# A change to a kernel

A Trainium2 kernel in raw Bass. Each change is traced through the code before it is run; then its result is given, and at the end why.

## The inputs

From the reference program:

~~~python
D_MODEL = 1024
BATCH = 1
SEQ = 1024
DEPTH = 2
N_META = 16
CONV_CH = 512
CONV_K = 31
ATT_HEADS = 8
HEAD_DIM = 64
ATT_WIDTH = ATT_HEADS * HEAD_DIM
IDX_HEADS = 8
IDX_DIM = 64
TOPK_MAX = 256
Q_BLOCK = 128
ROPE_THETA = 10000.0
AB_SPLIT_WIDTHS = (CONV_CH, CONV_CH, ATT_WIDTH, ATT_WIDTH, ATT_WIDTH, IDX_HEADS * IDX_DIM, IDX_DIM, IDX_HEADS)
RNN_WIDTH = 1280
RNN_BLOCKS = 10
RNN_BLOCK_W = RNN_WIDTH // RNN_BLOCKS
RNN_CONV_K = 4
RG_C = 8.0
N_GROUPS = 4
EXPERTS_PER_GROUP = 8
N_EXPERTS = N_GROUPS * EXPERTS_PER_GROUP
TOP_K_INNER = 2
D_EXPERT = 512
EXPERT_BLOCK = 128
LN_EPS = 1e-5
DN_ALPHA = (2 * DEPTH) ** 0.25
DN_BETA = (8 * DEPTH) ** -0.25
N_EVEN = (DEPTH + 1) // 2
N_ODD = DEPTH // 2
kernel_name = 'hybrid_conv_dsa_rglru_hmoe'
~~~

The reference program's inputs, by name, type and shape:

~~~text
x: float32 [1, 1024, 1024]
meta_tokens: float32 [16, 1024]
ab_w_in: float32 [1, 1024, 3144]
ab_conv_w: float32 [1, 31, 512]
ab_conv_b: float32 [1, 512]
ab_ln_g: float32 [1, 512]
ab_ln_b: float32 [1, 512]
ab_w_out: float32 [1, 1024, 1024]
c_w_in: float32 [1, 1024, 2560]
c_conv_w: float32 [1, 4, 1280]
c_conv_b: float32 [1, 1280]
c_gate_a_w: float32 [1, 10, 128, 128]
c_gate_a_b: float32 [1, 1280]
c_gate_x_w: float32 [1, 10, 128, 128]
c_gate_x_b: float32 [1, 1280]
c_lambda: float32 [1, 1280]
c_w_out: float32 [1, 1280, 1024]
moe_router_group_w: float32 [2, 1024, 4]
moe_router_group_b: float32 [2, 4]
moe_router_expert_w: float32 [2, 1024, 32]
moe_router_expert_b: float32 [2, 32]
moe_w_gate: float32 [2, 32, 1024, 512]
moe_w_up: float32 [2, 32, 1024, 512]
moe_w_down: float32 [2, 32, 512, 1024]
ln_mix_g: float32 [2, 1024]
ln_mix_b: float32 [2, 1024]
ln_ffn_g: float32 [2, 1024]
ln_ffn_b: float32 [2, 1024]
~~~

## The kernel

This version passes the check below. Parts that the changes do not touch are left out, as marked.

~~~python
from contextlib import ExitStack
import numpy as np
import concourse.bass as bass
from concourse import mybir
ALU = mybir.AluOpType
ACT = mybir.ActivationFunctionType
F32 = mybir.dt.float32
F32R = mybir.dt.float32r
BF16 = mybir.dt.bfloat16
I32 = mybir.dt.int32
U32 = mybir.dt.uint32
X = mybir.AxisListType.X
P = 128
D = 1024
KC = D // P
META = 16
SEQ = 1024
T = META + SEQ
TP = 1044
TC = TP // 3
NB = 1 + SEQ // P
CONV_CH, CONV_K = 512, 31
CT = CONV_CH // P
HEADS, HD = 8, 64
TOPK = 256
RNN = 1280
RT = RNN // P
# ... lines 28 to 32 left out
MAXB = -(-(2 * T + NE * (P - 1)) // P)
# ... lines 34 to 38 left out
EARLY_GATES = 2
PAIRS = INDEX_PAIRS + GLU_PAIRS + 4
ROT_PAIRS = PAIRS - GLU_PAIRS
ROT_QI, ROT_KI, ROT_Q, ROT_K = 0, 2, 3, 5
KEY_BITS = 32
# ... lines 44 to 54 stand in the diff
C_ROW = C_IB + MAXB
C_META = C_ROW + 1
# ... lines 57 to 71 left out
class Chain:
    def __init__(self, eng, sem, base=0):
        self.eng, self.sem, self.base, self.n = eng, sem, base, 0
    def link(self, ins):
        self.n += 1
        ins.then_inc(self.sem, 1)
        self.eng.wait_ge(self.sem, self.base + self.n)
class Ctx:
    inner = []
    def __init__(self, nc, part=False):
        self.nc, self.part, self.stack, self.sems = nc, part, ExitStack(), []
# ... lines 83 to 86 left out
    def __exit__(self, *a):
        done = self.stack.__exit__(*a)
# ... lines 89 to 95 left out
    def sb(self, name, shape, dtype=F32, side=None):
        return self.stack.enter_context(self.nc.sbuf_tensor(name, shape, dtype, side=side))
    def ps(self, name, shape):
        return self.stack.enter_context(self.nc.psum_tensor(name, shape, F32))
    def sem(self, name):
        self.sems.append(self.nc.alloc_semaphore(name))
        return self.sems[-1]
# ... lines 103 to 106 left out
def project_pairs(nc, name, hT_hi, hT_lo, w_d, pair0, loops, act_step, step, last_step, steps, store, extra,
                  weights, beside, beside_act, prefetch, behind_act, behind_pool):
    with Ctx(nc) as c:
        raw, w_hi, w_lo = weights
        stages = c.sb(name + "_stage", [P, 2, 2, TP])
        tmp = extra(c)
        ps = [c.ps(name + f"_ps{s}", [P, 3, 512]) for s in range(2)]
        w_loaded = [c.sem(name + f"_w_loaded{s}") for s in range(2)]
        hi_done = [c.sem(name + f"_hi{s}") for s in range(2)]
        lo_done = [c.sem(name + f"_lo{s}") for s in range(2)]
# ... lines 117 to 119 left out
        chain = c.sem(name + "_chain")
# ... lines 121 to 170 left out
        def lows_and_steps(eng):
# ... lines 172 to 175 left out
            def work(kind, p, steps0):
# ... lines 177 to 181 left out
                if kind == 0:
                    eng.wait_ge(stored, p * STORE_INC + STORE_INC)
                ch = Chain(eng, chain, steps0)
                step(eng, ch, kind, stages[:, p % 2, :, :], tmp, p, next_low).then_inc(used, 1)
                assert ch.n == steps[kind]
            eng.sem_inc(used, 1)
            for s in range(2):
                eng.sem_inc(lo_done[s], 1)
# ... lines 190 to 202 left out
        def _(dve):
# ... lines 204 to 206 left out
            last_step(dve, stages[:, (n_pairs - 1) % 2, 0, :], ps[1][:, :, 0:TC], n_pairs - 1).then_inc(finished, 1)
            dve.wait_ge(finished, 1)
        @block.tensor
        def _(pe):
            with pe.Fori(0, n_pairs) as p:
                for s in range(2):
                    pe.wait_ge(lo_done[s], p + 1)
                    pe.wait_ge(taken[s], p + 1)
                    for j in range(3):
                        for k in range(KC):
                            a, m = slice(k * P, (k + 1) * P), slice(j * TC, (j + 1) * TC)
# ... lines 218 to 223 stand in the diff
    def store(eng, t, r, stored):
        for h4 in range(4):
            eng.dma_start(rot_d[bass.ds(r + rot0, 1), h4, :, :, :].rearrange("a h p n -> (a p) h n"),
                          t["ro"][32 * h4:32 * h4 + 32, :, :]).then_inc(stored, 16)
    def act_step(act, kind, stage, ps, s, p):
        fn = ACT.Sigmoid if kind and s == 0 else ACT.Copy
# ... lines 230 to 237 stand in the diff
        ch.link(eng.tensor_tensor(u[:, 1, :], stage[:, 1, :], sin, ALU.mult))
        ch.link(eng.tensor_tensor(ro[:, 0, :], u[:, 0, :], u[:, 1, :], ALU.subtract))
        between()
        eng.tensor_tensor(u[:, 0, :], stage[:, 0, :], sin, ALU.mult)
# ... lines 242 to 249 stand in the diff
PICKED = [b for b in range(NB) if WIDTH[b] > TOPK]
NPICK = len(PICKED)
# ... lines 252 to 263 left out
def index_and_gates(nc, hT_d, hT_hi, hT_lo, w_d, cs, cos_d, sin_d, small, const, logits, rot_d, stage, score, qi, glu, weights, relu_out):
# ... lines 265 to 272 left out
    with Ctx(nc) as c:
        raw, w_hi, w_lo = weights
        ki_hi, ki_lo = c.sb("ki_hi", [P, TP], F32R), c.sb("ki_lo", [P, TP], F32R)
        wi, tail = c.sb("wi", [P, NB, HEADS]), c.sb("ix_tail", [P, HEADS, TAIL])
        bank = c.ps("ix_banks", [P, 8, 512])
# ... lines 278 to 282 left out
        h_hi_done, h_lo_done, w_hi_done, w_lo_done, tile_mm, taken, turned, stored, cs_loaded, small_loaded, zeroed, chain = (
# ... lines 284 to 424 left out
        def _(dve):
# ... lines 426 to 430 left out
            def h_low(k):
                dve.wait_ge(h_hi_done, k + 1)
                dve.tensor_tensor(hT_lo[:, k, :], h_raw[:, k % RAW, :], hT_hi[:, k, :].bitcast(F32), ALU.subtract).then_inc(h_lo_done, 1)
# ... lines 434 to 444 left out
            def q_low(h):
                dve.wait_ge(q_loaded[h // 2], 32)
                dve.tensor_copy(qi[0:64, h, :], qi[0:64, h, :].bitcast(F32)).then_inc(q_copied, 1)
                dve.wait_ge(q_hi_done, h + 1)
# ... lines 449 to 456 stand in the diff
            w_low(0)
            h_low(0)
# ... lines 459 to 476 left out
            dve.tensor_tensor(ki_lo[:], k_raw[:], ki_hi[:].bitcast(F32), ALU.subtract).then_inc(ki_lo_done, 1)
# ... lines 478 to 587 left out
class Keys:
    STEPS = 3
# ... lines 590 to 592 left out
    def in_psum(self, c):
        ps = c.ps("key_ps", [P, 512])
# ... lines 595 to 636 left out
    def count_on_act(self, act, i, step, act_counted, score, junk):
        act.wait_ge(step, i * self.STEPS + (self.BEFORE + 1))
        for b in ON_ACT:
            n = PICKED.index(b)
            at = sum(WIDTH[m] for m in ON_ACT if m < b)
            act.activation(junk[:, at:at + WIDTH[b]], score[:, AT[b]:AT[b] + WIDTH[b]], ACT.Sign, scale=-1.0,
                           bias=self.cand[:, n:n + 1].bitcast(F32), accum_out=self.cnt[:, n:n + 1].bitcast(F32)).then_inc(act_counted, 1)
# ... lines 644 to 646 left out
def project_v(nc, const, hT_hi, hT_lo, raw, loaded, first_chunk, v, score, keys, glu, glu_d, load_first):
    W = HEADS * HD
    with Ctx(nc) as c:
        own_hi, own_lo = c.sb("wv_hi", [P, KC - 1, W], F32R), c.sb("wv_lo", [P, KC - 1, W], F32R)
        hi, lo = ([one] + [own[:, k, :] for k in range(KC - 1)] for one, own in zip(first_chunk, (own_hi, own_lo)))
        z_, eq_, cum_ = c.sb("vs_z", [P, 2, T]), c.sb("vs_eq", [P, T]), c.sb("vs_cum", [P, T])
        masked = c.sb("masked", [P, 1])
# ... lines 654 to 660 stand in the diff
        def halves(b, odd):
            n = toks(b)
            src = ps[b % VB][0:n, :].rearrange("p (t o d) -> p t o d", o=2, d=HD)[:, :, odd, :]
# ... lines 664 to 666 left out
        def row(n):
            b = PICKED[n]
            return b, WIDTH[b], score[:, AT[b]:AT[b] + WIDTH[b]]
# ... lines 670 to 680 stand in the diff
            sp.wait_ge(glu_in, 16 * PH)
        @block.gpsimd
        def _(pool):
            pool.memset(v[:, 0, :, :].bitcast(F32), 0.0).then_inc(v_zero, 1)
# ... lines 685 to 690 stand in the diff
                m, n = slice(tok0(b), tok0(b) + toks(b)), toks(b)
                return mm3(pe, ps[b % VB][0:n, :], (hT_hi[:, k, m], hT_lo[:, k, m]), (hi[k], lo[k]), k == 0, k == KC - 1)
# ... lines 693 to 705 left out
        def _(act):
            def take(b):
# ... lines 708 to 710 left out
                for odd in range(2):
                    src, own, _ = halves(b, odd)
                    act.activation(own, src, ACT.Copy).then_inc(v_hi_done, 1)
# ... lines 714 to 719 left out
            def mask(n):
# ... lines 721 to 723 left out
                act.activation(s, z_[:, n % 2, 0:w], ACT.Identity, bias=masked[:], scale=-NEG).then_inc(mask_done, 1)
# ... lines 725 to 739 left out
        def _(dve):
            ch = Chain(dve, chain)
            def lows(b):
                for odd in range(2):
                    src, own, other = halves(b, odd)
                    dve.wait_ge(v_hi_done, 2 * b + 2)
                    dve.tensor_tensor(other, src, own.bitcast(F32), ALU.subtract).then_inc(v_lo_done, 1)
# ... lines 747 to 773 left out
ORDER = (0, 8, 1, 7, 2, 6, 3, 5, 4)
STEPS = [(h, b) for h in range(HEADS) for b in ORDER]
N = len(STEPS)
PAIR_END = 2 * NB
GROUP = 4
def key_groups(b):
    return [range(j, min(j + GROUP, b + 1)) for j in range(0, b + 1, GROUP)]
AHEAD, EARLY_GROUPS, DEN_AFTER = 3, 2, 2
def group_order():
    at, norm_at, k = [None] * N, [], 0
# ... lines 784 to 793 left out
def denominator_at(n):
    t, g = divmod(n + 1 - DEN_AFTER - PAIR_END, PAIR_END)
    return [(t, g)] if t >= 0 and g < 3 else []
# ... lines 797 to 813 stand in the diff
                sp.dma_start(raw[p0:p0 + 64, j, :], head_rows(rot_d, row, (h, 1))[:, 0, :]).then_inc(loaded, 16)
# ... lines 815 to 824 stand in the diff
        sm, pr = d.sb("sm", [P, 2, T]), d.sb("pr", [P, 2, T])
        pT = d.sb("pT", [P, 2, NB, 2, P], F32R)
        o_low = d.sb("o_low", [P, 2, 2, P])
# ... lines 828 to 836 stand in the diff
        s_ps = d.ps("s_ps", [P, 3 * 512])
        t_ps = [d.ps(f"t_ps{i}", [P, 512]) for i in range(2)]
        o_ps = [d.ps(f"o_ps{i}", [P, 512]) for i in range(2)]
        c_ps = d.ps("c_ps", [P, 512])
        hi0_done, hi_done, lo_done = d.sem("qk_hi0"), d.sem("qk_hi"), d.sem("qk_lo")
# ... lines 842 to 854 stand in the diff
            return o_ps[u % 2][:].rearrange("p (i a q) -> p i a q", i=2, a=2)
        def place(n):
            u = UNITS[UNIT_OF[n]]
            return 0 if len(u) == 1 else int(STEPS[n][1] == max(STEPS[m][1] for m in u))
# ... lines 859 to 861 left out
        def groups(n, early):
            part = slice(0, EARLY_GROUPS) if early else slice(EARLY_GROUPS, None)
            return list(enumerate(key_groups(STEPS[n][1]), at[n]))[part]
        def every(row):
            return row[:].rearrange("p (a n) -> p a n", a=1).broadcast_to([P, W4, NPH])
        block = d.block()
# ... lines 868 to 889 stand in the diff
                sp.dma_start(aT[:, t, :], a_d[P * t:P * (t + 1), :, :].rearrange("c r n -> c (r n)")).then_inc(a_loaded, 16)
            sp.wait_ge(loaded, 64 * HEADS)
            sp.wait_ge(a_loaded, 16 * CT)
        @block.gpsimd
        def _(pool):
            def split(h, part):
                s, j = h % 2, part // 2
                hi, lo, rows = ((qs, qs, slice(64, P)), (k_hi, k_lo, slice(0, P)))[j]
                if part == 0:
                    pool.wait_ge(loaded, 64 * (h + 1))
                    if h >= 2:
                        pool.wait_ge(s_mm, (h - 1) * NB)
                if part % 2 == 0:
                    pool.tensor_scalar(hi[:, s, :], raw[:, j, :], 1.0, None, ALU.mult).then_inc(hi_done, 1)
                else:
                    pool.wait_ge(hi_done, 2 * (h - 1) + j + 1)
# ... lines 906 to 938 stand in the diff
            pool.wait_ge(out_lo, ahead.split)
        @block.tensor
        def _(pe):
# ... lines 942 to 969 stand in the diff
                pe.wait_ge(sq_done, t + 1)
                if t == 0:
                    pe.wait_ge(mean_done, 1)
                for i in range(W4):
                    last = pe.matmul(c_ps[:, 0:NPH], phase, spare[:, t % 2, i, :], start=t == 0 and i == 0, stop=t == CT - 1 and i == W4 - 1)
# ... lines 975 to 995 left out
            def values(n):
                h, b = STEPS[n]
                q, u = toks(b), UNIT_OF[n]
                pe.wait_ge(t_free, at[n] + len(key_groups(b)))
# ... lines 1000 to 1005 left out
            def denominators(t, g):
                k, js = norm_at[t][g], key_groups(NB - 1)[g]
                pe.wait_ge(rden_done, t + 1)
                pe.wait_ge(t_free, k - 1)
                for j in js:
                    a, q = (j % GROUP) * P, toks(j)
# ... lines 1012 to 1018 stand in the diff
            turned(0, True)
            turned(0, False)
            for n in range(N + 3 * DEN_AFTER):
                m = FIRST_TAPS + n * (TAPS_A + TAPS_B)
                if n + AHEAD < N:
                    scores(n + AHEAD)
                taps(range(min(m, TAPS), min(m + TAPS_A, TAPS)))
                if n + 1 < N:
                    turned(n + 1, True)
                taps(range(min(m + TAPS_A, TAPS), min(m + TAPS_A + TAPS_B, TAPS)))
                if n + 1 < N:
                    turned(n + 1, False)
                if n < N:
                    values(n)
                for t, g in denominator_at(n):
                    denominators(t, g)
                if MEAN_AT <= n < MEAN_AT + MEAN_STEPS:
                    means(range((n - MEAN_AT) * CG // MEAN_STEPS, (n + 1 - MEAN_AT) * CG // MEAN_STEPS))
                if VAR_AT <= n < VAR_AT + CT:
# ... lines 1038 to 1059 stand in the diff
                t = n - CENTRE_AT - 1
                if 0 <= t < CT:
                    act.wait_ge(cen_done, t + 1)
                    if t >= 2:
                        act.wait_ge(var_mm, t - 1)
                    act.activation(spare[:, t % 2, :, :], tile(t), ACT.Square).then_inc(sq_done, 1)
# ... lines 1066 to 1069 left out
                if 0 <= t < CT:
                    act.wait_ge(normed, t + 1)
                    act.wait_ge(halved, 1)
                    if t >= 2:
# ... lines 1074 to 1080 stand in the diff
                q, w = toks(b), WIDTH[b]
                act.wait_ge(s_read, n + 1)
                if n >= 2:
                    act.wait_ge(t_mm, at[n - 2] + len(key_groups(STEPS[n - 2][1])))
                act.activation(pr[0:q, n % 2, 0:w], sm[0:q, n % 2, 0:w], ACT.Exp, bias=nmx[0:q, n % 2:n % 2 + 1],
                               scale=-1.0, accum_out=den[0:q, b, h:h + 1]).then_inc(exp_done, 1)
            def p_high(n, early):
# ... lines 1088 to 1090 left out
                for k, js in groups(n, early):
                    act.wait_ge(t_mm, k + 1)
                    rows = key_rows(n)
                    src = t_ps[k % 2][0:rows, 0:len(js) * P].rearrange("p (j q) -> p j q", q=P)[:, :, 0:q]
                    act.activation(pT[0:rows, n % 2, js[0]:js[-1] + 1, 0, 0:q], src, ACT.Copy).then_inc(p_hi_done, 1)
            def o_lows(u):
                h, (m, q, _) = STEPS[UNITS[u][0]][0], rows_of(u)
                own, other = ((slice(0, HD), slice(HD, P)), (slice(HD, P), slice(0, HD)))[h % 2]
                act.wait_ge(pv_mm, UNITS[u][-1] + 1)
# ... lines 1100 to 1116 stand in the diff
            p_high(0, False)
            for n in range(N + 1):
# ... lines 1119 to 1128 left out
        def _(dve):
# ... lines 1130 to 1137 left out
            def p_low(n, early):
# ... lines 1139 to 1141 left out
                for k, js in groups(n, early):
                    dve.wait_ge(p_hi_done, turned_before[n] + k - at[n] + 1)
                    rows = key_rows(n)
                    src = t_ps[k % 2][0:rows, 0:len(js) * P].rearrange("p (j q) -> p j q", q=P)[:, :, 0:q]
                    two = pT[0:rows, n % 2, js[0]:js[-1] + 1, :, 0:q]
                    dve.tensor_tensor(two[:, :, 1, :], src, two[:, :, 0, :].bitcast(F32), ALU.subtract).then_inc(t_free, 1)
# ... lines 1148 to 1173 left out
            def beside(n):
                t = n - CENTRE_AT
                if 0 <= t < CT:
                    dve.wait_ge(mean_done, 1)
                    dve.tensor_tensor(tile(t), tile(t), every(mean), ALU.subtract).then_inc(cen_done, 1)
                if n == VAR_AT + CT:
                    dve.wait_ge(var_mm, CT)
                    dve.tensor_scalar(std, c_ps[:, 0:NPH], 1.0 / CONV_CH, EPS, ALU.mult, ALU.add).then_inc(eps_done, 1)
# ... lines 1182 to 1186 left out
                if 0 <= t < CT:
                    dve.tensor_tensor(tile(t), tile(t), every(mean), ALU.mult).then_inc(normed, 1)
                t = n - OUT_AT
# ... lines 1190 to 1201 stand in the diff
            dve.wait_ge(hi0_done, 1)
            dve.tensor_tensor(qs[64:P, 0, :], raw[64:P, 0, :], qs[64:P, 0, :].bitcast(F32), ALU.subtract).then_inc(lo_done, 1)
            dve.wait_ge(hi0_done, 2)
            dve.tensor_tensor(k_lo[:, 0, :], raw[:, 1, :], k_hi[:, 0, :].bitcast(F32), ALU.subtract).then_inc(lo_done, 1)
# ... lines 1206 to 1245 left out
        self.both, self.run = (c.sb("pick_" + n, [P, NB, NE], BF16, side=RIGHT) for n in ("both", "run"))
# ... lines 1247 to 1278 left out
        last = pe.matmul(out, self.tri[:, 0, :], self.both[:, b, :], start=True, stop=b == first)
# ... lines 1280 to 1283 left out
        sel, at, at_i = work
# ... lines 1285 to 1301 left out
class Ahead:
    def __init__(self, c, name, raw, homes, split):
        self.raw, self.homes, self.split = raw, homes, split
        self.loaded = [c.sem(name + f"_wl{k}") for k in range(len(raw))]
# ... lines 1306 to 1308 left out
    def split_all(self, pool, hi_done, lo_done):
        for k in range(self.split):
            hi, lo = self.homes[k]
            pool.wait_ge(self.loaded[k], 16)
            pool.tensor_scalar(hi, self.raw[k], 1.0, None, ALU.mult).then_inc(hi_done, 1)
            pool.wait_ge(hi_done, k + 1)
            pool.tensor_tensor(lo, self.raw[k], hi.bitcast(F32), ALU.subtract).then_inc(lo_done, 1)
def mix_out(nc, name, const, srcs, w_d, resid_d, gb_d, wr_d, rb_d, h_d, sum_d, logits, picks, first, ahead, first_parts, scratch=None):
# ... lines 1317 to 1324 left out
        at = next(at for at, (_, _, ks, _) in enumerate(src_tiles) if starts[i] < ks.stop)
# ... lines 1326 to 1335 left out
    with Ctx(nc) as c:
        S, H, A = ahead.split, len(ahead.homes), len(ahead.raw)
        own_raw = c.sb(name + "_raw", [P, RAW - A, D]) if A < RAW else None
        raw = [ahead.raw[k] if k < A else own_raw[:, k - A, :] for k in range(RAW)]
# ... lines 1340 to 1349 left out
        loaded = ahead.loaded + [c.sem(name + f"_wl{s}") for s in range(A, RAW)]
# ... lines 1351 to 1356 left out
        w_hi_done, w_lo_done, x_hi_done, x_lo_done, mm, normed, t_mm, t_taken, l_mm, l_done, chain, res_used = (
# ... lines 1358 to 1361 left out
        N = len(blocks)
# ... lines 1363 to 1541 left out
        self.bank = bank
# ... lines 1543 to 1560 left out
class Sums:
    def __init__(self, c, name, raw, sum_d, gb_d, first, out0):
        self.raw, self.sum_d, self.gb_d, self.out0 = raw, sum_d, gb_d, out0
        self.blocks = list(range(first, NB))
        self.gains_loaded = c.sem(name + "gbl")
        self.loaded = [c.sem(name + f"xl{n}") for n in range(len(self.blocks))]
    def rows(self, n):
# ... lines 1568 to 1578 left out
def experts(nc, name, const, picks, h_d, sum_d, wg_d, wu_d, wd_d, first, raw, sums, rest=None):
# ... lines 1580 to 1583 left out
    with Ctx(nc) as c:
# ... lines 1585 to 1610 left out
        gates, is_g, by_slot = t3("_gates", 2), c.sb(name + "_isg", [P, 2, NB, MAXB]), c.sb(name + "_bys", [P, MAXB])
# ... lines 1612 to 1615 left out
        bank = c.ps(name + "banks", [P, 8, 512]) if rest is None else rest.bank
# ... lines 1617 to 1620 left out
        lo_done = [c.sem(name + f"_lo{i}") for i in range(NCH)]
        chain, act_sem, count_mm, rank_mm, rank_read, placed, hot_b, slots_mm, blk_done, blk_mm, listed, indexed, hot_g, by_slot_mm, by_slot_done = (
            c.sem(name + n) for n in ("_c", "_a", "_cm", "_m", "_rr", "_pld", "_hb", "_sm", "_bd", "_bm", "_ls", "_in", "_hg", "_bym", "_byd"))
# ... lines 1624 to 2098 left out
        self.raw, self.w_hi, self.w_lo = raw, hi, lo
        self.bank = c.ps("odd_banks", [P, 8, 512])
        self.ps = [self.bank[:, 3 * s:3 * s + 3, :] for s in range(2)]
        self.w_loaded = [c.sem(f"odd_w_loaded{s}") for s in range(2)]
        self.hi_done, self.lo_done, self.tile_mm = (c.sem("odd_" + n) for n in ("hi", "lo", "mm"))
# ... lines 2104 to 2117 left out
def combine(nc, name, const, sums, out_d, hT_hi, hT_lo, beside, odd):
    blocks, x = sums.blocks, sums.rows
    N = len(blocks)
    with Ctx(nc) as c:
# ... lines 2122 to 2125 left out
        chain, padded, gain_in, var_done, root_done, scales, centred, gained, normed, t_mm, hi_d, lo_d = (
# ... lines 2127 to 2231 left out
def last_norm(nc, name, const, sums, rest, out_d):
    blocks, x = sums.blocks, sums.rows
    N = len(blocks)
    with Ctx(nc) as c:
# ... lines 2236 to 2306 left out
        def _(pool):
# ... lines 2308 to 2310 left out
            def bias(n):
# ... lines 2312 to 2323 left out
LAST_GATES = {len(ODD_TILES) - 2: (18, 20, 24), len(ODD_TILES) - 1: (1, 2, 3)}
def gates_in(n):
    if n in LAST_GATES:
        done = sum(len(steps) for m, steps in LAST_GATES.items() if m < n)
# ... lines 2328 to 2331 left out
def gated_recurrence(nc, const, hT_hi, hT_lo, w_pairs_d, odd, wab, wab_loaded, rp, gate, ahead, w_out_d):
    B_A, B_X, LAM, CB, CW = 0, RT, 2 * RT, 3 * RT, 4 * RT
    NT, NU = len(ODD_TILES), len(GATE_UNITS)
    with Ctx(nc) as c:
# ... lines 2336 to 2338 left out
        ps, lo_done, tile_mm, taken = odd.ps, odd.lo_done, odd.tile_mm, c.sem("odd_taken")
        last_third, third_taken, last_out = c.sem("odd_third"), c.sem("odd_third_taken"), c.sem("rg_last_out")
        g_ps = [odd.bank[:, 6 + s, :] for s in range(2)]
        out_hi, out_lo = c.sem("out1_hi"), c.sem("out1_lo")
        lam_d, neg_d, zero_d, chain = (c.sem("rg_" + n) for n in ("lam", "neg", "z", "ch"))
# ... lines 2344 to 2356 left out
        def _(pe):
            def project(n):
                gates = gates_in(n)
# ... lines 2360 to 2446 left out
        def _(dve):
# ... lines 2448 to 2489 left out
            dve.wait_ge(h_d, RT)
            for j in range(3):
                m = slice(j * TC, min((j + 1) * TC, T))
                dve.wait_ge(third_taken, j + 1)
                dve.tensor_tensor(gate[:, RT - 1, m], tt[:, (RT - 1) % 2, m], gate[:, RT - 1, m], ALU.mult).then_inc(last_out, 1)
            dve.wait_ge(last_out, 3)
        @block.gpsimd
        def _(pool):
# ... lines 2498 to 2501 left out
            def out(t):
                pool.wait_ge(h_d, t + 1)
                pool.wait_ge(taken, 2 * t + 3)
                pool.tensor_tensor(gate[:, t, 0:T], tt[:, t % 2, :], gate[:, t, 0:T], ALU.mult).then_inc(y_d, 1)
# ... lines 2506 to 2514 left out
            pool.wait_ge(y_d, RT - 1)
            pool.wait_ge(out_lo, ahead.split)
def trunk(nc, A, out):
    dram = lambda n, s, d=F32: nc.dram_tensor(n, s, d).ap()
# ... lines 2519 to 2537 stand in the diff
                def load_first(sp):
# ... lines 2539 to 2545 stand in the diff
                        cs = e.sb("cos_sin", [P, 2, TP], side=RIGHT)
                        weights = [e.sb("qki_w_raw", [P, 2, KC * P], side=RIGHT)] + [
                            e.sb("qki_w_" + n, [P, 2, KC * P], F32R, side=RIGHT) for n in ("hi", "lo")]
                        with Ctx(nc) as f:
                            qi = f.sb("qi", [P, HEADS, TP], F32R, side=RIGHT)
                            stage, relu_out = (pre[:, a * TP:(a + 2) * TP].rearrange("p (s n) -> p s n", s=2) for a in (0, 2))
# ... lines 2552 to 2555 left out
                        wv_first, wv_split = [d.sb("wv_first_" + n, [P, HEADS * HD], F32R) for n in ("hi", "lo")], e.sem("wv_split")
# ... lines 2557 to 2561 left out
                        def value_high(act):
                            act.wait_ge(wv_loaded[0], 16)
                            act.activation(wv_first[0][:], wv_raw[:, 0, :], ACT.Copy).then_inc(wv_split, 1)
                        def value_low(pool):
                            pool.wait_ge(wv_split, 1)
                            pool.tensor_tensor(wv_first[1][:], wv_raw[:, 0, :], wv_first[0][:].bitcast(F32), ALU.subtract).then_inc(wv_split, 1)
# ... lines 2568 to 2570 left out
                        def load_wv(sp):
                            for k in range(KC):
                                sp.dma_start(wv_raw[:, k, :], A["wv"][k * P:(k + 1) * P, :]).then_inc(wv_loaded[k], 16)
                        rotary_pairs(nc, "qkg", hT_hi, hT_lo, A["w_even"], INDEX_PAIRS, [(0, PAIRS - INDEX_PAIRS - GLU_PAIRS),
                                     (PAIRS - INDEX_PAIRS - GLU_PAIRS, PAIRS - INDEX_PAIRS - EARLY_GATES)],
                                     cs, rot_d, ROT_Q, glu, weights=weights, beside=search_beside,
                                     beside_act=count_beside, prefetch=load_wv,
                                     behind_act=value_high, behind_pool=value_low)
# ... lines 2579 to 2588 stand in the diff
        with Ctx(nc, part=True) as c:
            with Ctx(nc) as d:
                with Ctx(nc) as e:
# ... lines 2592 to 2599 left out
                    ahead = Ahead(c, "m1", [odd_raw[:, k, :] for k in range(2)], [(odd_hi[:, k, :], odd_lo[:, k, :]) for k in range(2)], 1)
                    def load_odd(sp):
                        for n, (t, s) in enumerate(ODD_TILES[:2]):
                            sp.dma_start(odd_raw[:, n, :], A["w_odd"][t, :, s, :]).then_inc(odd.w_loaded[n], 16)
                        sp.dma_start(wab[:], A["w_rg"]).then_inc(wab_loaded, 16)
# ... lines 2605 to 2609 left out
        with Ctx(nc, part=True) as c:
# ... lines 2611 to 2614 left out
def lay_out(i):
# ... lines 2616 to 2639 left out
    const = np.zeros((P, C_ALL), np.float32)
# ... lines 2641 to 2650 left out
    for first in range(2):
# ... lines 2652 to 2658 left out
    band, c, taps = np.zeros((CG, PH, GC, SHIFTS, PH, GC), np.float32), np.arange(GC), f["ab_conv_w"][0]
# ... lines 2660 to 2665 left out
    A = {
# ... lines 2667 to 2692 left out
~~~

## The check

Each version is built for the chip and then run in the instruction-level simulator with its race detector on. The run must end, and the outputs must be finite and agree with the reference within bounds. A version can fail by a data race, a semaphore race, a deadlock, NaN or inf, wrong values, a read of memory that it has not written, or a refusal by the build. The simulator fills memory that was never written with NaN and refuses most reads of bytes that still belong to an earlier tile. The race detector takes semaphore waits and drains, with what follows from them, as order. Queue order serves between TensorE's matmuls and transposes, except in the row-tile case below; on another engine it does not order a compute instruction's write after an earlier compute instruction's read, whatever the distance. It also counts as data races, when nothing orders them, two engines on one PSUM bank and 32-partition quadrant, reads included; two matmuls from different row tiles of one tiling mode into one bank and quadrant; and two Pool instructions in which different Q7 cores both read or both write the same 16 partitions, the cores being counted from each operand's start partition. A wait on an engine's compute instruction covers its earlier compute instructions. Most reads of SBUF or PSUM bytes last written under another tensor's name are refused, padding included.

## Change 1, to the kernel above

~~~diff
--- before.py
+++ after.py
@@ -44,11 +44,12 @@
 RAW = 4
 PAIR_TILES = 2 * (4 + GLU_PAIRS - EARLY_GATES)
 ROUNDS_AT = [4] + 9 * [1, 2] + [1] + (2 * PAIR_TILES - 19) * [0]
-PH = 4
-NPH, TPH = T // PH, TP // PH
+PH = 8
+NPH = T // PH
 SHIFTS = -(-(CONV_K + PH - 1) // PH)
 CG = CONV_CH * PH // P
 GC = P // PH
+PAD = SHIFTS - 1
 C_ID, C_TRI, C_ONE, C_CAUSAL, C_I32 = 0, 128, 256, 384, 512
 C_I128 = C_I32 + NE
 C_IB = C_I128 + P
@@ -218,6 +219,11 @@
                             last = mm3(pe, ps[s][:, j, 0:TC], (w_hi[:, s, a], w_lo[:, s, a]),
                                        (hT_hi[:, k, m], hT_lo[:, k, m]), k == 0, k == KC - 1)
                     last.then_inc(mm_done[s], 1)
+def glu_tile(glu, t):
+    return glu[:, t * T:(t + 1) * T].rearrange("p (r n) -> p r n", r=PH)
+def phase_runs(a, b):
+    first, last = min(-(-a // PH) * PH, b), b // PH * PH
+    return [(i, j) for i, j in ((a, first), (first, last), (last, b)) if j > i]
 def rotary_pairs(nc, name, hT_hi, hT_lo, w_pairs_d, pair0, loops, cs, rot_d, rot0, glu=None, **kw):
     def extra(c):
         return {"u": c.sb(name + "_u", [P, 2, TP]), "ro": c.sb(name + "_ro", [P, 2, TP])}
@@ -230,8 +236,8 @@
         return act.activation(stage[:, s, :].rearrange("p (j n) -> p j n", j=3), ps[:, :, 0:TC], fn)
     def step(eng, ch, kind, stage, t, p, between=None):
         if kind:
-            tile = glu[:, (p - loops[0][1]) * TP:(p - loops[0][1] + 1) * TP].rearrange("p (r n) -> p r n", r=PH)
-            by_phase = lambda s: stage[:, s, :].rearrange("p (n r) -> p r n", r=PH)
+            tile = glu_tile(glu, p - loops[0][1])
+            by_phase = lambda s: stage[:, s, 0:T].rearrange("p (n r) -> p r n", r=PH)
             return eng.tensor_tensor(tile, by_phase(0), by_phase(1), ALU.mult)
         cos, sin, u, ro = cs[:, 0, :], cs[:, 1, :], t["u"], t["ro"]
         eng.tensor_tensor(u[:, 0, :], stage[:, 0, :], cos, ALU.mult)
@@ -242,8 +248,15 @@
         ch.link(eng.tensor_tensor(u[:, 1, :], stage[:, 1, :], cos, ALU.mult))
         return eng.tensor_tensor(ro[:, 1, :], u[:, 0, :], u[:, 1, :], ALU.add)
     def last_step(eng, gates, ps, p):
-        tile = glu[:, (p - loops[0][1]) * TP:(p - loops[0][1] + 1) * TP].rearrange("p (r j n) -> p r j n", r=PH, j=3)
-        return eng.tensor_tensor(tile, gates.rearrange("p (j n r) -> p r j n", j=3, r=PH), ps.rearrange("p j (n r) -> p r j n", r=PH), ALU.mult)
+        tile = glu_tile(glu, p - loops[0][1])
+        for j in range(3):
+            for a, b in phase_runs(j * TC, min((j + 1) * TC, T)):
+                r, n = a % PH, a // PH
+                rows = min(PH, b - a)
+                by_phase = lambda x: x.rearrange("p (n r) -> p r n", r=rows)
+                last = eng.tensor_tensor(tile[:, r:r + rows, n:n + (b - a) // rows], by_phase(gates[:, a:b]),
+                                         by_phase(ps[:, j, a - j * TC:b - j * TC]), ALU.mult)
+        return last
     project_pairs(nc, name, hT_hi, hT_lo, w_pairs_d, pair0, loops, act_step, step, last_step, [3, 0], store, extra, **kw)
 WIDTH = [tok0(b) + toks(b) for b in range(NB)]
 AT = [sum(WIDTH[:b]) for b in range(NB + 1)]
@@ -449,8 +462,8 @@
                 dve.tensor_tensor(qi[64:P, h, :], qi[64:P, h, :].bitcast(F32), relu_out[64:P, h % 2, :], ALU.subtract
                                   ).then_inc(q_lo_done, 1)
             def multiply(p):
-                tile = glu[:, (CT - EARLY_GATES + p) * TP:(CT - EARLY_GATES + p + 1) * TP].rearrange("p (r n) -> p r n", r=PH)
-                by_phase = lambda s: stage[:, s, :].rearrange("p (n r) -> p r n", r=PH)
+                tile = glu_tile(glu, CT - EARLY_GATES + p)
+                by_phase = lambda s: stage[:, s, 0:T].rearrange("p (n r) -> p r n", r=PH)
                 dve.wait_ge(gate_taken, 6 * (p + 1))
                 dve.tensor_tensor(tile, by_phase(0), by_phase(1), ALU.mult).then_inc(gated, 1)
             dve.memset(logits[:], 0.0).then_inc(zeroed, 1)
@@ -654,7 +667,7 @@
         ones = lambda w: const[:, C_ONE:C_ONE + 1].broadcast_to([P, w])
         ps = [c.ps(f"v_ps{s}", [P, 512]) for s in range(VB)]
         hi_done, lo_done, mm_done, v_hi_done, v_lo_done = (c.sem(n) for n in ("wv_hi_done", "wv_lo_done", "v_mm", "v_hi", "v_lo"))
-        chain, glu_out, glu_in = c.sem("vs_chain"), c.sem("glu_out"), c.sem("glu_in")
+        chain, glu_out, glu_in, glu_padded = c.sem("vs_chain"), c.sem("glu_out"), c.sem("glu_in"), c.sem("glu_padded")
         signed, z_done, mask_done, plain, v_zero = (
             c.sem("vs_" + n) for n in ("signed", "z_done", "mask_done", "plain", "v_zero"))
         block = c.block()
@@ -670,11 +683,10 @@
         @block.sync
         def _(sp):
             for t in range(CT):
-                sp.dma_start(glu_d[P * t:P * (t + 1), :, :], glu[:, t * TP:(t + 1) * TP].rearrange("p (r n) -> p r n", r=PH)
-                             ).then_inc(glu_out, 16)
+                sp.dma_start(glu_d[P * t:P * (t + 1), :, :], glu_tile(glu, t)).then_inc(glu_out, 16)
             sp.wait_ge(glu_out, 16 * CT)
             for r in range(PH):
-                sp.dma_start(glu[GC * r:GC * (r + 1), :].rearrange("p (g n) -> p g n", g=CG),
+                sp.dma_start(glu[GC * r:GC * (r + 1), :].rearrange("p (g n) -> p g n", g=CG)[:, :, PAD:],
                              glu_d.rearrange("(g c) r n -> c g r n", c=GC)[:, :, r, :]).then_inc(glu_in, 16)
             sp.wait_ge(lo_done, KC - 1)
             load_first(sp)
@@ -685,6 +697,9 @@
             for k in range(1, KC):
                 pool.wait_ge(hi_done, k)
                 pool.tensor_tensor(lo[k], raw[:, k, :], hi[k].bitcast(F32), ALU.subtract).then_inc(lo_done, 1)
+            pool.wait_ge(glu_out, 16 * CT)
+            pool.memset(glu[:].rearrange("p (g n) -> p g n", g=CG)[:, :, 0:PAD], 0.0).then_inc(glu_padded, 1)
+            pool.wait_ge(glu_padded, 1)
         @block.tensor
         def _(pe):
             def product(b, k):
@@ -797,17 +812,17 @@
 UNITS = [[n] if n % NB == 0 else [n, n + 1] for n in range(N) if n % NB == 0 or n % NB % 2 == 1]
 UNIT_OF = {n: u for u, ns in enumerate(UNITS) for n in ns}
 PAIR_UNITS = len(UNITS) // (HEADS // 2)
-BANDS, BAND_RING = SHIFTS * 3, 2
-FIRST_TAPS, TAPS_A, TAPS_B = 2 * BANDS, 5, 4
-TAPS = CG * BANDS
+BAND_RING, CONV_SLOTS, RAW_AT = 3, 2, 2 * TP
+FIRST_TAPS, TAPS_A, TAPS_B = BAND_RING * SHIFTS, 2, 2
+TAPS = CG * SHIFTS
 CONV_STEPS = -(-(TAPS - FIRST_TAPS) // (TAPS_A + TAPS_B))
 W4 = CG // CT
-BESIDE_PART = {0: 0, 1: 1, 3: 2}
+HEAD_BEFORE_BAND = {7 * (h - 1): h for h in range(2, HEADS) if 7 * (h - 1) < CG}
 MEAN_STEPS = 4
 MEAN_AT, CENTRE_AT, VAR_AT, ROOT_AT, SCALE_AT, SWISH_AT, OUT_AT = (CONV_STEPS + n for n in (1, 6, 8, 13, 15, 17, 18))
 def first_loads(pre, rot_d, band_d, band_loaded, loaded):
     b_raw = pre[:, 0:BAND_RING * SHIFTS * P].rearrange("p (s n) -> p s n", s=BAND_RING)
-    raw = pre[:, BAND_RING * SHIFTS * P:].rearrange("p (s n) -> p s n", s=2)
+    raw = pre[:, RAW_AT:].rearrange("p (s n) -> p s n", s=2)
     def load_head(sp, h):
         for j, row in enumerate((ROT_Q, ROT_K)):
             for p0 in (0, 64):
@@ -815,10 +830,9 @@
     def load_band(sp, g):
         sp.dma_start(b_raw[:, g % BAND_RING, :], band_d[g]).then_inc(band_loaded[g % BAND_RING], 16)
     return b_raw, raw, load_head, load_band
-def attention_and_conv(nc, first, band_loaded, loaded, const, v, score, oT, glu4, cb, lnp, a_d, aT, bands, ahead, w_out_d):
+def attention_and_conv(nc, first, band_loaded, loaded, const, v, score, oT, glu4, cb, lnp, a_d, aT, ahead, w_out_d):
     at, norm_at = group_order()
     turned_before = [sum(len(key_groups(b)) for _, b in STEPS[:n]) for n in range(N + 1)]
-    PAD = SHIFTS - 1
     with Ctx(nc) as d:
         b_raw, raw, read_head, read_band = first
         qs, k_hi, k_lo = (d.sb(n, [P, 2, TP], F32R) for n in ("q_hi_lo", "k_hi", "k_lo"))
@@ -828,9 +842,7 @@
         nmx, warm = d.sb("nmx", [P, 2]), d.sb("exp_warm", [P, 1])
         den, rden = (d.sb(n, [P, NB, HEADS]) for n in ("den", "rden"))
         rden_rows = d.sb("rden_rows", [P, NB, 2, HD])
-        b_hi, b_lo = (b[:].rearrange("p (s n) -> p s n", s=BAND_RING) for b in bands)
         out_hi, out_lo = d.sem("out_hi"), d.sem("out_lo")
-        g_hi, g_lo = (d.sb(n, [P, BAND_RING, PAD + NPH], F32R) for n in ("g4_hi", "g4_lo"))
         spare = d.sb("conv_spare", [P, 2, W4, NPH])
         mean, half = d.sb("conv_mean", [P, NPH]), d.sb("conv_half", [P, 2 * CG])
         std = spare[:, 0, 0, :]
@@ -842,13 +854,17 @@
         s_mm, s_read, exp_done, t_mm, p_hi_done, t_free, pv_mm, low_done, o_added, o_done, rden_one, rden_done, ready = (
             d.sem(n) for n in ("s_mm", "s_read", "exp_done", "t_mm", "p_hi", "t_free", "pv_mm", "o_low", "o_added",
                                "o_done", "rden_one", "rden_done", "at_ready"))
-        g_hi_done, b_hi_done, g_lo_done, b_lo_done, padded, conv_mm, conv_done, a_loaded = (
-            d.sem(n) for n in ("g4_hi_done", "band_hi_done", "g4_lo_done", "band_lo_done", "g4_padded", "conv_mm", "conv_done", "a_loaded"))
+        padded, conv_mm, conv_done, a_loaded = (d.sem(n) for n in ("pT_padded", "conv_mm", "conv_done", "a_loaded"))
         mu_mm, mean_done, cen_done, sq_done, var_mm, eps_done, std_done, rstd_done, normed, halved, turned_on, lined, swished, stored = (
             d.sem(n) for n in ("mu_mm", "mean_done", "cen_done", "sq_done", "var_mm", "eps_done", "std_done", "rstd_done", "conv_normed",
                                "halved", "tanh_done", "lined", "swished", "conv_stored"))
         def tile(t):
-            return glu4[:, W4 * t:W4 * (t + 1), 0:NPH]
+            return glu4[:, W4 * t:W4 * (t + 1), PAD:]
+        def group(g):
+            return glu4[:, g, PAD:]
+        def conv_out(g):
+            at = g % CONV_SLOTS * (512 // CONV_SLOTS)
+            return c_ps[:, at:at + NPH]
         def key_rows(n):
             return toks(STEPS[n][1])
         def outputs(u):
@@ -868,22 +884,25 @@
         @block.sync
         def _(sp):
             def load_band(g):
-                sp.wait_ge(b_lo_done, g - BAND_RING + 1)
+                sp.wait_ge(conv_mm, g - BAND_RING + 1)
                 read_band(sp, g)
-            for g in range(BAND_RING, 4):
-                load_band(g)
-            for h in range(1, HEADS):
+            def load_head(h):
                 sp.wait_ge(lo_done, 2 * h)
                 read_head(sp, h)
-                for g in range(min(3 * h + 1, CG), min(3 * h + 4, CG)):
-                    load_band(g)
-            sp.wait_ge(b_lo_done, CG)
+            load_head(1)
+            for g in range(BAND_RING, CG):
+                if g in HEAD_BEFORE_BAND:
+                    load_head(HEAD_BEFORE_BAND[g])
+                load_band(g)
+            sp.wait_ge(conv_mm, CG)
             ahead.load(sp, w_out_d, range(2))
+            for h in range(2 + len(HEAD_BEFORE_BAND), HEADS):
+                load_head(h)
             sp.wait_ge(lo_done, 2 * HEADS)
             ahead.load(sp, w_out_d, range(2, RAW))
             sp.wait_ge(swished, CT)
             for r in range(PH):
-                sp.dma_start(a_d.rearrange("(g c) r n -> c g r n", c=GC)[:, :, r, :], glu4[GC * r:GC * (r + 1), :, 0:NPH]
+                sp.dma_start(a_d.rearrange("(g c) r n -> c g r n", c=GC)[:, :, r, :], glu4[GC * r:GC * (r + 1), :, PAD:]
                              ).then_inc(stored, 16)
             sp.wait_ge(stored, 16 * PH)
             for t in range(CT):
@@ -906,33 +925,17 @@
                     pool.tensor_tensor(lo[rows, s, :], raw[rows, j, :], hi[rows, s, :].bitcast(F32), ALU.subtract
                                        ).then_inc(lo_done, 1)
                     pool.wait_ge(lo_done, 2 * h + j + 1)
-            def lows(g):
-                s = g % BAND_RING
-                pool.wait_ge(g_hi_done, g + 1)
-                pool.tensor_tensor(g_lo[:, s, PAD:], glu4[:, g, 0:NPH], g_hi[:, s, PAD:].bitcast(F32), ALU.subtract
-                                   ).then_inc(g_lo_done, 1)
-                if g == 0:
-                    return
-                pool.wait_ge(b_hi_done, g + 1)
-                pool.wait_ge(b_lo_done, g)
-                pool.tensor_tensor(b_lo[:, s, :], b_raw[:, s, :], b_hi[:, s, :].bitcast(F32), ALU.subtract).then_inc(b_lo_done, 1)
             def line(g):
                 pool.wait_ge(turned_on, g + 1)
-                pool.tensor_scalar(glu4[:, g, 0:NPH], glu4[:, g, 0:NPH], half[:, g:g + 1], half[:, CG + g:CG + g + 1], ALU.mult, ALU.add
+                pool.tensor_scalar(group(g), group(g), half[:, g:g + 1], half[:, CG + g:CG + g + 1], ALU.mult, ALU.add
                                    ).then_inc(lined, 1)
-            lows(0)
-            lows(1)
             pool.tensor_scalar(half[:], lnp[:], 0.5, None, ALU.mult).then_inc(halved, 1)
-            pool.wait_ge(b_lo_done, 2)
+            pool.wait_ge(lo_done, 2)
             for h in range(1, HEADS):
+                if h == HEADS - 1:
+                    ahead.split_all(pool, out_hi, out_lo)
                 for part in range(4):
-                    g = 3 * h - 1 + BESIDE_PART.get(part, CG)
-                    if g < CG:
-                        lows(g)
-                        pool.wait_ge(b_lo_done, g + 1)
                     split(h, part)
-            pool.wait_ge(conv_mm, CG)
-            ahead.split_all(pool, out_hi, out_lo)
             pool.wait_ge(halved, 1)
             for g in range(CG):
                 line(g)
@@ -942,28 +945,19 @@
             phase = const[:, C_PHASE:C_PHASE + P]
             def taps(ms):
                 for m in ms:
-                    g, r = divmod(m, BANDS)
-                    if g < FIRST_TAPS // BANDS:
-                        k, part = divmod(r, 2) if r < 2 * SHIFTS else (r - 2 * SHIFTS, 2)
-                    else:
-                        k, part = divmod(r, 3)
-                    s = g % BAND_RING
-                    if r == 0:
-                        pe.wait_ge(g_lo_done, g + 1)
-                        pe.wait_ge(b_hi_done, g + 1)
-                        if g:
-                            pe.wait_ge(conv_done, g)
-                    if part == 2 and k == 0:
-                        pe.wait_ge(b_lo_done, g + 1)
-                    w, a = slice(k * P, (k + 1) * P), slice(PAD - k, PAD - k + NPH)
-                    last = pe.matmul(c_ps[:, 0:NPH], (b_hi, b_hi, b_lo)[part][:, s, w], (g_hi, g_lo, g_hi)[part][:, s, a],
-                                     start=r == 0, stop=r == BANDS - 1)
-                    if r == BANDS - 1:
+                    g, k = divmod(m, SHIFTS)
+                    s, a = g % BAND_RING, PAD - k
+                    if k == 0:
+                        pe.wait_ge(band_loaded[s], 16 * (g // BAND_RING + 1))
+                        if g >= CONV_SLOTS:
+                            pe.wait_ge(conv_done, g - CONV_SLOTS + 1)
+                    last = pe.matmul(conv_out(g), b_raw[:, s, k * P:(k + 1) * P], glu4[:, g, a:a + NPH], start=k == 0, stop=k == SHIFTS - 1)
+                    if k == SHIFTS - 1:
                         last.then_inc(conv_mm, 1)
             def means(gs):
                 pe.wait_ge(conv_done, CG)
                 for g in gs:
-                    last = pe.matmul(c_ps[:, 0:NPH], phase, glu4[:, g, 0:NPH], start=g == 0, stop=g == CG - 1)
+                    last = pe.matmul(c_ps[:, 0:NPH], phase, group(g), start=g == 0, stop=g == CG - 1)
                 if g == CG - 1:
                     last.then_inc(mu_mm, 1)
             def variances(t):
@@ -1012,7 +1006,6 @@
                     last = pe.transpose(t_ps[k % 2][:, a:a + q], rden_rows[0:q, j, :, :].rearrange("p a d -> p (a d)"),
                                         const[0:q, C_ID:C_ID + q])
                 last.then_inc(t_mm, 1)
-            pe.wait_ge(padded, 3)
             taps(range(FIRST_TAPS))
             for n in range(AHEAD):
                 scores(n)
@@ -1038,22 +1031,13 @@
                     variances(n - VAR_AT)
         @block.scalar
         def _(act):
-            def highs(g):
-                s = g % BAND_RING
-                if g >= BAND_RING:
-                    act.wait_ge(conv_mm, g - BAND_RING + 1)
-                act.activation(g_hi[:, s, PAD:], glu4[:, g, 0:NPH], ACT.Copy).then_inc(g_hi_done, 1)
-                act.wait_ge(band_loaded[s], 16 * (g // BAND_RING + 1))
-                act.activation(b_hi[:, s, :], b_raw[:, s, :], ACT.Copy).then_inc(b_hi_done, 1)
             def take_conv(g):
                 act.wait_ge(conv_mm, g + 1)
-                act.activation(glu4[:, g, 0:NPH], c_ps[:, 0:NPH], ACT.Identity, bias=cb[:, g:g + 1]).then_inc(conv_done, 1)
+                act.activation(group(g), conv_out(g), ACT.Identity, bias=cb[:, g:g + 1]).then_inc(conv_done, 1)
             def beside(n):
-                done = lambda n: min(FIRST_TAPS + (n + 1) * (TAPS_A + TAPS_B), TAPS) // BANDS
+                done = lambda n: min(FIRST_TAPS + (n + 1) * (TAPS_A + TAPS_B), TAPS) // SHIFTS
                 for g in range(done(n - 1), done(n)):
                     take_conv(g)
-                    if g + BAND_RING < CG:
-                        highs(g + BAND_RING)
                 if n == MEAN_AT + MEAN_STEPS:
                     act.wait_ge(mu_mm, 1)
                     act.activation(mean[:], c_ps[:, 0:NPH], ACT.Copy, scale=1.0 / CONV_CH).then_inc(mean_done, 1)
@@ -1074,7 +1058,7 @@
                         act.wait_ge(swished, t - 1)
                     for i in range(W4):
                         g = W4 * t + i
-                        act.activation(spare[:, t % 2, i, :], glu4[:, g, 0:NPH], ACT.Tanh, bias=half[:, CG + g:CG + g + 1],
+                        act.activation(spare[:, t % 2, i, :], group(g), ACT.Tanh, bias=half[:, CG + g:CG + g + 1],
                                        scale=half[:, g:g + 1]).then_inc(turned_on, 1)
             def exps(n):
                 h, b = STEPS[n]
@@ -1100,17 +1084,14 @@
                 if u >= 2:
                     act.wait_ge(o_done, u - 1)
                 act.activation(o_low[own, u % 2, 0:m, 0:q], outputs(u)[other, 0:m, 0, 0:q], ACT.Copy).then_inc(low_done, 1)
-            highs(0)
-            highs(1)
             act.wait_ge(loaded, 64)
             act.activation(qs[:, 0, :], raw[:, 0, :], ACT.Copy).then_inc(hi0_done, 1)
             act.activation(k_hi[:, 0, :], raw[:, 1, :], ACT.Copy).then_inc(hi0_done, 1)
             act.activation(warm[:], const[:, C_ONE:C_ONE + 1], ACT.Exp)
             act.wait_ge(ready, 1)
-            act.wait_ge(padded, 3)
-            for g in range(FIRST_TAPS // BANDS):
+            act.wait_ge(padded, 1)
+            for g in range(FIRST_TAPS // SHIFTS):
                 take_conv(g)
-                highs(g + BAND_RING)
             exps(0)
             exps(1)
             p_high(0, True)
@@ -1190,12 +1171,8 @@
                 if 0 <= t < CT:
                     dve.wait_ge(lined, W4 * (t + 1))
                     dve.scalar_tensor_tensor(tile(t), spare[:, t % 2, :, :], 1.0, tile(t), ALU.add, ALU.mult).then_inc(swished, 1)
-            for part in (g_hi, g_lo):
-                dve.memset(part[:, :, 0:PAD].bitcast(F32), 0.0).then_inc(padded, 1)
             dve.memset(den[:], 1.0)
             dve.memset(pT[:, :, 0, :, :].bitcast(F32), 0.0).then_inc(padded, 1)
-            dve.wait_ge(b_hi_done, 1)
-            dve.tensor_tensor(b_lo[:, 0, :], b_raw[:, 0, :], b_hi[:, 0, :].bitcast(F32), ALU.subtract).then_inc(b_lo_done, 1)
             for i in range(2):
                 ins = dve.memset(t_ps[i][:], 0.0)
             ins.then_inc(ready, 1)
@@ -2519,19 +2496,20 @@
     rot_d = dram("rot", (ROT_PAIRS, 4, 2, 32, TP))
     h1_d, h2_d, h3_d = dram("h1", (T, D)), dram("h2", (T, D)), dram("h3", (SEQ, D))
     s1_d, s3_d = dram("sum1", (T, D)), dram("sum3", (SEQ, D))
-    glu_d, a_d = dram("glu_rows", (CONV_CH, PH, TPH)), dram("conv_rows", (CONV_CH, PH, NPH))
+    glu_d, a_d = dram("glu_rows", (CONV_CH, PH, NPH)), dram("conv_rows", (CONV_CH, PH, NPH))
     with Ctx(nc, part=True) as g:
         const = g.sb("const", [P, C_ALL])
-        cb, lnp, rp = g.sb("conv_b", [P, CG]), g.sb("lnp", [P, 2 * CG]), g.sb("rp", [P, 8 * RT])
+        rp = g.sb("rp", [P, 8 * RT])
         logits = g.sb("logits", [P, NB, NL])
         wv_loaded = [g.sem(f"wv_loaded{k}") for k in range(KC)]
         band_loaded, qk_loaded = [g.sem(f"band_loaded{i}") for i in range(BAND_RING)], g.sem("qk_loaded")
         with Ctx(nc, part=True) as c:
-            glu = c.sb("glu", [P, CG * TPH])
+            glu = c.sb("glu", [P, CG * (PAD + NPH)])
             score, keys = c.sb("score", [P, AT[-1]]), Keys(c)
             glu4 = glu[:].rearrange("p (g n) -> p g n", g=CG)
             aT = glu[:, 0:CT * T].rearrange("p (t x) -> p t x", t=CT)
-            pre = c.sb("pre", [P, BAND_RING * SHIFTS * P + 2 * TP])
+            pre = c.sb("pre", [P, RAW_AT + 2 * TP])
+            cb, lnp = c.sb("conv_b", [P, CG]), c.sb("lnp", [P, 2 * CG])
             with Ctx(nc) as x:
                 wv_raw = pre[:, 0:KC * HEADS * HD].rearrange("p (k n) -> p k n", k=KC)
                 first = first_loads(pre, rot_d, A["conv_band"], band_loaded, qk_loaded)
@@ -2539,7 +2517,8 @@
                     _, _, load_head, load_band = first
                     load_band(sp, 0)
                     load_head(sp, 0)
-                    load_band(sp, 1)
+                    for g in range(1, BAND_RING):
+                        load_band(sp, g)
                 with Ctx(nc) as d:
                     hT_hi, hT_lo = d.sb("hT_hi", [P, KC, TP], F32R), d.sb("hT_lo", [P, KC, TP], F32R)
                     with Ctx(nc) as e:
@@ -2579,10 +2558,10 @@
                     v = x.sb("v_hi_lo", [P, NB, HEADS, 2 * HD], F32R, side=RIGHT)
                     project_v(nc, const, hT_hi, hT_lo, wv_raw, wv_loaded, [one[:] for one in wv_first], v, score, keys, glu, glu_d, load_first)
                 oT = c.sb("oT", [P, 4, T])
-                bands = [c.sb("band_" + n, [P, BAND_RING * SHIFTS * P], F32R) for n in ("hi", "lo")]
+                homes = [c.sb("out0_" + n, [P, 2, D], F32R) for n in ("hi", "lo")]
                 ahead = Ahead(c, "m0", [pre[:, k * D:(k + 1) * D] for k in range(RAW)],
-                              [tuple(b[:, k * D:(k + 1) * D] for b in bands) for k in range(2)], 2)
-                attention_and_conv(nc, first, band_loaded, qk_loaded, const, v, score, oT, glu4, cb, lnp, a_d, aT, bands, ahead, A["w_out0"])
+                              [tuple(one[:, k, :] for one in homes) for k in range(2)], 2)
+                attention_and_conv(nc, first, band_loaded, qk_loaded, const, v, score, oT, glu4, cb, lnp, a_d, aT, ahead, A["w_out0"])
             picks = Picks(g)
             mix_out(nc, "m0", const, [(aT, CT, True), (oT, 4, False)], A["w_out0"],
                     A["h0"], A["ln_mix0"], A["wr0"], A["rb0"], h1_d, s1_d, logits, picks, 0, ahead, (4, 4), score[:, 0:4 * D])
~~~

### Trace

1. The hunks in order, no judgement.
 - Constants: PH 4→8, so NPH = 1040/8 = 130, SHIFTS = ceil(38/8) = 5, CG = 32, GC = 16, PAD = 4. TPH is gone.
 - `glu_tile` and `phase_runs` are new: tiles of T columns in `glu`, not TP.
 - `step`, `last_step` and `multiply` write `glu` by phase; `last_step` is now several DVE ops reading PSUM.
 - `project_v`: `glu_tile` stores, reload into `[:, :, PAD:]`, a Pool memset of the pads, semaphore `glu_padded`.
 - Conv constants: BAND_RING 3, CONV_SLOTS 2, RAW_AT 2088, FIRST_TAPS 15, TAPS_A = TAPS_B = 2, TAPS 160, `HEAD_BEFORE_BAND`.
 - `attention_and_conv`: `b_hi/b_lo/g_hi/g_lo` and their semaphores go; `group`, `conv_out` on `c_ps`.
 - Sync: the order of band, head and `ahead` loads. Pool: `lows` removed, `split_all` moved.
 - PE: one fp32 matmul per tap from `b_raw` and `glu4`. ACT: `highs` removed, `take_conv` reads `conv_out(g)`. DVE: pad memsets and first band low removed.
 - `trunk`: `glu` size, `pre` size, `cb`/`lnp` moved, `homes` replaces `bands`.

2. `last_step`, TC = 348. For j=0, `phase_runs(0,348)` gives (0,344) and (344,348). The first has rows 8 and n 0..43. The second has r=0, n=43, rows=4, writing `tile[:, 0:4, 43:44]`. For j=1, (348,352) has r=4, n=43, rows 4, and (352,696) fills n 44..87. For j=2, min(1044,1040) leaves (696,1040), n 87..130. All 8×130 elements are written once. PSUM reads are `ps[:, j, a - j*TC:...]`, at most 348 wide. The increment sits on the last DVE op and covers the earlier ones. One PSUM input and one SBUF input per op is legal. Closed.

3. `glu` size. Tiles end at 4×1040 = 4160; the buffer is 32×134 = 4288. The reload fills columns 4..133 of each group on 16 partitions for each r, 8×16 = 128 partitions. Can the memset of columns 0..3 meet a DMA? The stores read these bytes, but `pool.wait_ge(glu_out, 16 * CT)` precedes the memset, and the reload writes only `[:, :, PAD:]`. The bytes are disjoint. Every byte of each group is written under the name `glu` before conv reads it. Closed by that wait.

4. `pre` size. 2088+2088 = 4176 columns. Bands take 3×5×128 = 1920, below RAW_AT. `wv_raw` takes 4096, `stage` and `relu_out` end at 4×1044 = 4176, and the `ahead` raws end at 4096. Raws 0 and 1 end at 2048, below 2088, so `sp.wait_ge(conv_mm, CG)` is enough for them; raws 2 and 3 touch the head area and wait for `lo_done` 16. Closed.

5. Space. `pre` shrinks by 216 columns, `glu` grows by 112, and `cb` with `lnp` grows by 48. In the attention part the two F32R bands of 2304 columns go and the two homes of 2048 columns come, with the `g` buffers gone as well. No growth overall in what is printed.

6. Is the matmul legal? `b_raw` and `glu4` are both fp32 in SBUF over 128 partitions, and the output is 130 fp32 in PSUM within one bank. `a = PAD - k` runs 4..0, and `glu4[:, g, a:a + NPH]` stays in 0..134. Highest shift: (30+7)//8 = 4, so five shifts cover the taps. Closed.

7. Band ring. Load g waits `conv_mm` ≥ g-2, so group g-3 has finished reading slot g%3. PE waits `band_loaded[s]` ≥ 16·(g//3+1): g=0,1,2 wait 16; g=3 waits 32; g=31 (slot 1) waits 176, which is 11 loads (1,4,…,31). Each slot's next load follows PE's completion of its current user. Closed.

8. Could Sync's mixed order hang? `HEAD_BEFORE_BAND` = {7:2, 14:3, 21:4, 28:5}; heads 6 and 7 come after the conv.
 - Band 14 waits for head 3's load, which needs `lo_done` 6, so head 2's split, so `s_mm` ≥ 9. `scores(8)` is at n=5, while band 14 is first used at tap 70, n=13.
 - Band 21 needs head 3's split, `s_mm` ≥ 18, n=14; its first tap is 105, at n=22.
 - Band 28 needs head 4's split, `s_mm` ≥ 27, n=23; its first tap is 140, at n=31.
 - Conv ends at n=36. Head 6's first scores are issued at n=51, and its split needs `s_mm` ≥ 45, reached at n=41. Pool's `split_all` before head 7 needs only the loads after `conv_mm` 32. No cycle.

9. Removed waits. `padded` now counts only the `pT` memset, and ACT waits for 1. PE's `padded` wait went with the `g_hi`/`g_lo` pads, while the `glu` pads are made in the earlier block. Nothing is left waiting on `b_lo_done` or `g_hi_done` in the printed lines.

10. `c_ps` is `d.ps("c_ps", [P, 512])`: 2 KiB per partition, one bank. `conv_out(g)` starts at column 0 for even g and 256 for odd g. Do PE and ACT meet there? PE, group 0: waits for its band, issues 5 matmuls into columns 0..129, and the last increments `conv_mm` to 1. Group 1: waits only `band_loaded[1]` ≥ 16; `if g >= CONV_SLOTS` is false, so there is no `conv_done` wait. It issues 5 matmuls into columns 256..385.
 ACT: `take_conv(0)` waits `conv_mm` ≥ 1, then reads columns 0..129 through `conv_out(0)`. Nothing orders this read against group 1's matmuls. Both use all 128 partitions, so all four quadrants of the one bank. The Trainium skill's PSUM page says a TensorE write and a ScalarE read of one bank and quadrant collide even at disjoint columns, and asks for guarding by bank and quadrant.

11. Does another wait order the pair? ACT's waits before `take_conv(0)` are `loaded` 64, `ready` and `padded` 1, which follow DMA and DVE, not group 1's matmuls. PE's band 1 load is issued by `load_first`, before this block, so it does not depend on ACT. No order exists in either direction. A middle group, g=16, waits `conv_done` ≥ 15, so group 14 has been taken, but ACT's read of group 15 is free to run beside it. For g=31 the wait is 30, leaving group 30's read free. The old code waited `conv_done` ≥ g before each g, which kept the bank single-owner.

12. Values. `start` on group g+1 clears bits over the bank, but group g is already complete and its data is not cleared, so arithmetic is intact apart from the collision. `means` waits `conv_done` ≥ 32 before it reuses columns 0..129. Host layout and the mix order for PH = 8 are in lines left out.

13. Weighing. Sizes, phases, ring, head order and pads close. The two column slots of `c_ps` lie in one PSUM bank, and the wait lets PE write one while ACT reads the other, from group 1 on, on every schedule. The forecast is a data race reported as a PSUM bank conflict in the first taps of the attention block, ahead of any check of values.

Verdict before the run: it fails with a data race (chance of passing: 4 in 100).

### Result

The version failed with a data race.

~~~text
PsumBankConflict: PSUM bank conflict (core 0): Activation READ(c_ps) and the earlier PE WRITE(c_ps) both use PSUM bank 7, partitions 0-31, and nothing orders them: the earlier instruction is PE instruction #2059 and engine Activation is only synchronized with PE instructions through #2054.
Prior Instruction I-3596 :  PE Matmult out=[dt.float32@c_ps_set+256:[[512, 128], [1, 130]]] in=[dt.float32@glu_set+134:[[4288, 128], [1, 130]], dt.float32@pre_set+1152:[[4176, 128], [1, 128]]] start_tensor_calc=False stop_tensor_calc=True tile_size=(128, 128) tile_position=(0, 0)  update:S[conv_mm]++1
Current Instruction I-5393 : ACT Activation wait:S[conv_mm]>=1 out=[dt.float32@glu_set+4:[[4288, 128], [1, 130]]] in=[dt.float32@c_ps_set:[[512, 128], [1, 130]], dt.float32@conv_b_set:[[32, 128], [1, 1]], 1, 0] func=ActivationFunctionType.Identity  update:S[conv_done]++1
~~~

## Trying a fix

Steps 10 and 11 already found it: ACT's `take_conv(0)` reads `c_ps` columns 0..129 after `conv_mm` 1, synchronized through PE #2054, while #2059, group 1's fifth tap at `c_ps_set+256`, is unordered in bank 7. The bank needs one owner at a time.

~~~diff
--- before.py
+++ after.py
@@ -813,6 +813,6 @@
 UNIT_OF = {n: u for u, ns in enumerate(UNITS) for n in ns}
 PAIR_UNITS = len(UNITS) // (HEADS // 2)
-BAND_RING, CONV_SLOTS, RAW_AT = 3, 2, 2 * TP
-FIRST_TAPS, TAPS_A, TAPS_B = BAND_RING * SHIFTS, 2, 2
+BAND_RING, CONV_SLOTS, RAW_AT = 3, 1, 2 * TP
+FIRST_TAPS, TAPS_A, TAPS_B = BAND_RING * SHIFTS, 3, 2
 TAPS = CG * SHIFTS
 CONV_STEPS = -(-(TAPS - FIRST_TAPS) // (TAPS_A + TAPS_B))
@@ -820,5 +820,5 @@
 HEAD_BEFORE_BAND = {7 * (h - 1): h for h in range(2, HEADS) if 7 * (h - 1) < CG}
 MEAN_STEPS = 4
-MEAN_AT, CENTRE_AT, VAR_AT, ROOT_AT, SCALE_AT, SWISH_AT, OUT_AT = (CONV_STEPS + n for n in (1, 6, 8, 13, 15, 17, 18))
+MEAN_AT, CENTRE_AT, VAR_AT, ROOT_AT, SCALE_AT, SWISH_AT, OUT_AT = (CONV_STEPS + n for n in (9, 14, 16, 21, 23, 25, 26))
 def first_loads(pre, rot_d, band_d, band_loaded, loaded):
     b_raw = pre[:, 0:BAND_RING * SHIFTS * P].rearrange("p (s n) -> p s n", s=BAND_RING)
~~~

One slot makes group g wait `conv_done` g. Five taps per step end each group with its step, so PE's `conv_done` wait for the taps of a step is never for ACT's take of the same step. CONV_STEPS falls from 37 to 29; the offsets keep OUT_AT at 55, after `scores(53)` at step 50 frees Pool's last split. Band 28 is needed at step 25, after `scores(26)` at 23. The left-out ACT loop order and hidden value faults remain the risks, and they seem the smaller weight. Chance of passing: 82 in 100.

The patched version passed the check.

The run confirms that one slot, five taps per step and the later offsets pass together; the patched version was not run on a chip. It tested neither the tap counts nor the offsets alone, so the need for them is unproven. The patch cures the fault: PE takes `c_ps` again only after ACT's read. It gives up the second slot's overlap of PE with ACT and the 2 and 2 tap pacing. With two slots kept, another place for the order is the wait itself: both its bound, `g - CONV_SLOTS + 1`, and its guard, `if g >= CONV_SLOTS:`, which skips group 1, would have to change. That was not run, and whether it fits the order of ACT's takes rests on loop lines left out.

## Why change 1 failed

The deciding rule, in the message and the Trainium skill's PSUM page, is bank × quadrant, not address. In the passing kernel `pe.wait_ge(conv_done, g)` stood before every group after the first, so one engine held the bank at a time. The page measured TensorE-write against ScalarE-read raising `PSUM_COLLISION` and spoiling reads, disjoint columns included. A chip would be harmed whenever the two accesses overlap; that was not run here.

The trace in hindsight. The forecast was right, for the right cause. Steps 10 and 11 decided it. The recounts agree: 5 shifts, 130 columns, `conv_done` ≥ 15 before group 16 and ≥ 30 before group 31, 176 for the last band of slot 1. No step named a second fault. The failing run shows only the first conflict, so it does not by itself settle steps 2 to 9. The patched version leaves the phase writes, pads, sizes, operand kinds and band ring of steps 2, 3, 4, 6 and 7 as they were, and its pass supports them. Step 8's load order also stands, but its step numbers do not carry over: at five taps per step bands 14, 21 and 28 are first used at n = 11, 18 and 25, still after n = 5, 14 and 23, and the conv ends at n = 28. Its hang check at four taps per step stays unrun. Step 12 leaves the host layout to lines left out; the pass supports its values.

To carry over. When an accumulator is split into slots so that TensorE can run ahead of the ScalarE or VectorE reader, work out which 2 KiB bank and quadrants each slot occupies. If two slots share a bank and any quadrant of it, the writer must still wait for the reader's previous take, or that take must wait for the write, whatever the column offsets.
